# A change to a kernel

A Trainium2 kernel in Tile. Each change is traced through the code before it is run; then its result is given, and at the end why.

## The inputs

From the reference program:

~~~python
D_MODEL = 1024
BATCH = 1
SEQ = 256
DEPTH = 2
CHUNK = 64
SSD_HEAD_DIM = 64
SSD_WIDTH = D_MODEL // 2
SSD_HEADS = SSD_WIDTH // SSD_HEAD_DIM
SSD_GROUPS = 2
SSD_HPG = SSD_HEADS // SSD_GROUPS
SSD_STATE = 64
SSD_CONV = 4
SSD_XBC = SSD_WIDTH + 2 * SSD_GROUPS * SSD_STATE
RWKV_HEAD_DIM = 64
RWKV_WIDTH = D_MODEL // 4
RWKV_HEADS = RWKV_WIDTH // RWKV_HEAD_DIM
RWKV_DECAY_RANK = 32
RWKV_ICLR_RANK = 32
RWKV_GATE_RANK = 64
RWKV_SPLITS = [RWKV_WIDTH, RWKV_WIDTH, RWKV_WIDTH, RWKV_DECAY_RANK, RWKV_ICLR_RANK, RWKV_GATE_RANK]
RWKV_IN = sum(RWKV_SPLITS)
RWKV_GN_EPS = 64e-5
GLA_VALUE_DIM = 64
GLA_WIDTH = D_MODEL // 4
GLA_HEADS = GLA_WIDTH // GLA_VALUE_DIM
GLA_KEY_DIM = GLA_VALUE_DIM // 2
GLA_QK_WIDTH = GLA_HEADS * GLA_KEY_DIM
GLA_GATE_RANK = 16
GLA_GATE_TEMP = 16.0
MIX_WIDTH = SSD_WIDTH + RWKV_WIDTH + GLA_WIDTH
IN_SPLITS = [SSD_WIDTH, SSD_XBC, SSD_HEADS, RWKV_IN, GLA_QK_WIDTH, GLA_QK_WIDTH, GLA_WIDTH, GLA_WIDTH, GLA_GATE_RANK]
N_GROUPS = 4
~~~

The reference program's inputs, by name, type and shape:

~~~text
x: float32 [1, 256, 1024]
ln_in_g: float32 [1024]
ln_in_b: float32 [1024]
w_in: float32 [2, 1024, 2968]
ssd_conv_w: float32 [2, 4, 768]
ssd_conv_b: float32 [2, 768]
ssd_dt_bias: float32 [2, 8]
ssd_a_log: float32 [2, 8]
ssd_d: float32 [2, 8]
ssd_norm_g: float32 [2, 512]
rwkv_mu: float32 [2, 896]
rwkv_w0: float32 [2, 256]
rwkv_w2: float32 [2, 32, 256]
rwkv_a0: float32 [2, 256]
rwkv_a2: float32 [2, 32, 256]
rwkv_g2: float32 [2, 64, 256]
rwkv_k_k: float32 [2, 256]
rwkv_k_a: float32 [2, 256]
rwkv_r_k: float32 [2, 4, 64]
rwkv_ln_g: float32 [2, 256]
rwkv_ln_b: float32 [2, 256]
gla_w_a2: float32 [2, 16, 128]
gla_b_a: float32 [2, 128]
gla_norm_g: float32 [2, 256]
w_out: float32 [2, 1024, 1024]
ln1_g: float32 [2, 1024]
ln1_b: float32 [2, 1024]
moe_w_rg: float32 [2, 1024, 4]
moe_b_rg: float32 [2, 4]
moe_w_re: float32 [2, 1024, 32]
moe_b_re: float32 [2, 32]
moe_w_gate: float32 [2, 32, 1024, 512]
moe_w_up: float32 [2, 32, 1024, 512]
moe_w_down: float32 [2, 32, 512, 1024]
ln2_g: float32 [2, 1024]
ln2_b: float32 [2, 1024]
~~~

## The kernel

This version passes the check below. Parts that the changes do not touch are left out, as marked.

~~~python
import math
from contextlib import ExitStack, nullcontext
import concourse.bass as bass
import concourse.tile as tile
from concourse import mybir
from concourse.bass import ds
from concourse._compat import with_exitstack
F32 = mybir.dt.float32
F32R = mybir.dt.float32r
I32 = mybir.dt.int32
AF = mybir.ActivationFunctionType
OP = mybir.AluOpType
AX = mybir.AxisListType
L, T, D = 2, 256, 1024
N_IN = 2968
NE, FF = 32, 512
CAP = 64
NR = 5
NH = 10
PB = dict(r=3, d=3, s=2)
WB = dict(x=13, r=27, d=9, s=7, sh=4)
PRI = ("r", "side", "s", "g", "d")
LS = 2.0
GO = 0
CAP_R = 2.5
KW = 1.0
DL = 2.0
NA = 3
GR = 2
KINDS = ("xxxx", "xxxx", "rrrr", "rrrr", "rrrr", "R", "R", "R", "R", "R", "H", "H", "H", "H", "H",
         "rrrd", "ddds", "dsss", "xxxx", "xxxx", "rrrr", "rrrr", "rrrr")
ISSUE = ((5, 6, 0, 1, 7, 2, 3, 4, 8, 15, 9, 10, 11, 12, 13, 14, 16), (18, 20, 19, 21, 22))
ZT = "r"
ZZ = "r"
COLS = dict(r=(1288, 256), v=(1800, 256), bc=(1024, 256), x0=(512, 256), x1=(768, 256), gg=(2696, 256), z0=(0, 256),
            z1=(256, 256), gk=(2312, 128), gv=(2440, 256))
ORDER = ("r", "v", "bc", "x0", "x1", "gk", "gv", "gg", "z0", "z1")
OUTS = (0, 1, 2, 3)
RA = (1, 1, 1, 1)
RB_ = (0, 0, 1, 1)
PR = 0
XG = (0, 1, 2)
LX = 1
WE = 1
SP = 2
FIRST = "lrq"
FT = "ddds"
Q2 = ("xxxx", "xxxx", "xxxx", "rrrr", "rrrr", "rrrr", "rrrr")
QT = ("rrrr",) * 4
TAIL = 9
FRONT = 1
SMB = 1
LNEXP = "natural_log_exp_and_others"
SUBV = 2
SV = 4
QO = (1, 0, 0, 1)
# ... lines 57 to 60 left out
for _n, _c in [("cw", 24), ("cb", 6), ("sng", 4), ("mu", 7), ("w0", 2), ("a0", 2), ("kk", 2),
# ... lines 62 to 68 left out
for _n, _c in [("ident", 128), ("eps", 6), ("sel", 8), ("ones", 128), ("strict", 128), ("blk", 128), ("rmask", 128),
               ("iota", 64), ("big", 72), ("cen", 128), ("aid", 128), ("sel16", 8)]:
    CC[_n] = _o
    _o += _c
NCC = _o
for _n, _c in [("m384", 384), ("neg", 128), ("lev", 384), ("lev1T", 64), ("id64", 64)]:
    CC[_n] = _o
    _o += _c
NCM = _o
NC0 = 142
@with_exitstack
def hybrid_trunk(ctx, tc, x, w_in, w_sm, pp, sw, rows, w_r, lnv, cst, w_out,
                 w_gate, w_up, w_down, out, dbg=None, stages=None):
    nc = tc.nc
    const = ctx.enter_context(tc.tile_pool(name="const", bufs=1))
    ring = ctx.enter_context(tc.tile_pool(name="ring", bufs=NR))
    hring = ctx.enter_context(tc.tile_pool(name="hring", bufs=NH))
    wk = ctx.enter_context(tc.tile_pool(name="wk", bufs=1))
    sm = ctx.enter_context(tc.tile_pool(name="sm", bufs=SMB))
    psp = ctx.enter_context(tc.tile_pool(name="psp", bufs=8, space=bass.MemoryType.PSUM))
    def shaped(t, shape):
        n = 1
        for s in shape:
            n *= s
        v = t[:, 0:n]
        if len(shape) == 2:
# ... lines 95 to 100 stand in the diff
        t = tag or cur[0]
        t = "r" if t == "x" else t
        return shaped(psp.tile([128, 512], F32, tag="ps_" + t, name="ps", bufs=PB[t]), shape)
    def w512(*shape, name="w", tag=None):
        t = tag or cur[0]
        return shaped(wk.tile([128, 512], F32, tag="w_" + t, name=name, bufs=WB[t]), shape)
    def w256(*shape, name="w", tag=None):
        t = (tag or cur[0]) + "h"
        return shaped(wk.tile([128, 264], F32, tag="w_" + t, name=name, bufs=WB[t]), shape)
    def quarters(name, tag=None):
        return [[w512(512, name=name, tag=tag) for n in range(2)] for t in range(2)]
    def small(n, name, bufs=None, dt=F32):
        return sm.tile([128, n], dt, tag=name, name=name, bufs=bufs)
    mm = nc.tensor.matmul
    tabs = {AF.Tanh, AF.Silu, AF.Exp, AF.Ln}
    last_t = [None]
    def chain_t(i):
        if last_t[0] is not None:
            after(i, last_t[0])
        last_t[0] = i
    def act(out, in_, func, **kw):
        i = nc.scalar.activation(out, in_, func, **kw)
        if func in tabs:
            chain_t(i)
        return i
    def tables(name):
# ... lines 127 to 130 left out
    V = nc.vector
    G = nc.gpsimd
    flat = lambda a: a.rearrange("p a b -> p (a b)")
# ... lines 134 to 150 left out
    def constants(l, i, k):
# ... lines 152 to 154 left out
        elif i == 1:
# ... lines 156 to 159 left out
        elif i == 2:
# ... lines 161 to 166 left out
    def c(name, n=None, off=0):
        o = CC[name] + off
        return C[:, o:o + n]
    ident = c("ident", 128)
# ... lines 171 to 173 left out
    cen = c("cen", 128)
    eps_kk, eps_gn, eps_rms, eps_ln, one_c, mhalf = (c("eps", 1, i) for i in range(6))
    HS = [slice(0, 64), slice(64, 128)]
# ... lines 177 to 188 left out
    def norm_stats(h, t):
# ... lines 190 to 195 left out
        V.bn_aggr(out=mv, in_=flat(stv))
        i = V.tensor_scalar(rs[:, 0:1], mv[:, 1:2], 1e-5, None, op0=OP.add)
        scaled[0] = i
        powed[0] = G.tensor_tensor(out=rs[:, 1:2], in0=rs[:, 0:1], in1=mhalf, op=OP.pow)
# ... lines 200 to 209 left out
    def setup():
        for l in range(L):
            G.tensor_scalar(DP[:, l, 0:7], p_(l, "mu", 0, 7), -1.0, 1.0, op0=OP.mult, op1=OP.add)
            G.tensor_scalar(DP[:, l, 7:11], p_(l, "w0", 0, 4), 0.5, None, op0=OP.mult)
            G.tensor_scalar(DP[:, l, 11:13], p_(l, "ka", 0, 2), 0.5, None, op0=OP.mult)
            for o, n, k in ((15, "D", 4), (19, "sng", 4), (23, "gng", 2)):
                G.tensor_scalar(DP[:, l, o:o + k], p_(l, n, 0, k), 0.5, None, op0=OP.mult)
            G.tensor_scalar(DP[:, l, 13:15], p_(l, "ka", 0, 2), -0.5, 1.0, op0=OP.mult, op1=OP.add)
    last_x = [None, None]
    rows_gb = []
    def transposed(src, h, g, b, between):
        pt = [ps(2, 256, tag="rrrs"[kq]) for kq in range(4)]
        st = [norm_stats(src, t) for t in range(2)]
        for t in range(2):
            normalize(src, h, t, st[t])
            for k in range(8):
                nc.tensor.transpose(pt[k // 2][:, k % 2, t * 128:(t + 1) * 128],
                                    h[t][k // 4][:, (k % 4) * 128:(k % 4 + 1) * 128], ident)
        o, hi, lo = ([w512(2, 256, name=n, tag=t) for kq in range(4)] for n, t in (("xT", "r"), ("xh", "x"), ("xl", "x")))
        def evac(kq):
            for a in range(2):
                k = kq * 2 + a
                if kq % 2:
                    V.tensor_scalar(o[kq][:, a], pt[kq][:, a], g[:, k:k + 1], b[:, k:k + 1], op0=OP.mult, op1=OP.add)
                else:
                    act(o[kq][:, a], pt[kq][:, a], AF.Identity, scale=g[:, k:k + 1], bias=b[:, k:k + 1])
        def parts(kq):
            if kq % 2:
                last_x[kq // 2] = act(hi[kq].bitcast(F32R), o[kq], AF.Copy)
            else:
                V.tensor_copy(out=hi[kq].bitcast(F32R), in_=o[kq])
            (G if kq in XG else V).tensor_tensor(out=lo[kq].bitcast(F32R), in0=o[kq], in1=hi[kq], op=OP.subtract)
# ... lines 242 to 247 left out
        return [(hi[k // 2][:, k % 2].bitcast(F32R), lo[k // 2][:, k % 2].bitcast(F32R)) for k in range(8)]
    def affine(h, gi):
        for n in range(2):
            for i, op in ((0, OP.mult), (1, OP.add)):
# ... lines 252 to 254 left out
                for t in range(2):
                    G.tensor_tensor(out=h[t][n], in0=h[t][n], in1=r, op=op)
                yield
    def bcast_rows():
# ... lines 259 to 264 left out
        for n in range(2):
            rows_gb.append([w512(512, name="lnv", tag="x") for i in range(2)])
            for i in range(2):
# ... lines 268 to 270 left out
                act(rows_gb[n][i], p, AF.Copy)
    def finish(h, rows):
# ... lines 273 to 288 left out
        after(G.tensor_tensor(out=o[0][1], in0=o[0][1], in1=rows[1][0], op=OP.mult), powed[0])
        i = shifted(0, 0, V)
        after(scaled_(1, 1), i)
        G.tensor_tensor(out=o[0][1], in0=o[0][1], in1=rows[1][1], op=OP.add)
# ... lines 293 to 300 left out
    def split(w, eng=None):
        n = w.shape[1:]
        hi = shaped(hring.tile([128, 1024], F32, tag="wh", name="whi"), n)
        i = act(hi.bitcast(F32R), w, AF.Copy)
# ... lines 305 to 308 left out
        if eng is None:
            eng = G if nsub[0] % SUBV == 0 and nsub[0] > SV else V
        lo = shaped(hring.tile([128, 1024], F32, tag="wh", name="wlo"), n)
        i = eng.tensor_tensor(out=lo.bitcast(F32R), in0=w, in1=hi, op=OP.subtract)
        if eng is V and normed[0] is not None:
            after(i, normed[0])
        return hi.bitcast(F32R), lo.bitcast(F32R)
    def mm3(out, lhs, rhs, start, stop):
        mm(out, lhsT=lhs[0], rhs=rhs[0], start=start, stop=False)
        mm(out, lhsT=lhs[0], rhs=rhs[1], start=False, stop=False)
        mm(out, lhsT=lhs[1], rhs=rhs[0], start=False, stop=stop)
# ... lines 320 to 339 left out
    def load_rows(src, kind):
        k, n = src.shape[0] // 128, src.shape[1]
# ... lines 342 to 361 left out
    class Weights:
        def __init__(self, l):
            self.w, self.wp, self.k = {}, {}, {}
            nsub[0] = 0
            for i, (n, o, k) in enumerate([("lrq", 2056, 256), ("k", 1544, 256)] + [(n, *COLS[n]) for n in ORDER]):
                v, k = load_in(l, o, k)
                self.w[n] = v.rearrange("p (k c) -> p k c", k=8)
                constants(l, i, self.k)
            for i in OUTS:
                v = slot().rearrange("p (k c) -> p k c", k=2)
                nc.sync.dma_start(out=v, in_=w_out[l, i * 256:(i + 1) * 256, :].rearrange("(k p) c -> p k c", p=128))
                self.w[i] = v
            self.order = [(n, m) for n in self.w for m in range(1 if n == "gk" else 2)]
        def ahead(self, n, eng=None):
            while self.order and len(self.wp) < n:
                n_, m = self.order.pop(0)
                w = self.w[n_]
                self.wp[n_, m] = split(w[:, m] if isinstance(n_, int) else w[:, m * 4:(m + 1) * 4] if n_ == "gv"
                                       else w[:, :, m * 128:(m + 1) * 128], eng)
        def parts(self, nm, m):
            while (nm, m) not in self.wp:
                self.ahead(len(self.wp) + 1)
            r = self.wp.pop((nm, m))
            self.ahead(NA)
            return r
    def mixer(l, h, xT, gi, W, WR):
        clock, blocked = [0.0], set()
        class Shared(dict):
            def __setitem__(self, k, v):
                dict.__setitem__(self, k, v)
                at[k] = clock[0] + DL
                blocked.clear()
        at = {}
# ... lines 395 to 401 stand in the diff
        def proj(nm, nm_=2):
            p = ps(2, 256)
            for m in range(nm_):
                wp = W.parts(nm, m)
                if nm == FIRST and m == 0:
                    for j, (a, b) in enumerate(((0, 0), (1, 0), (0, 1))):
                        for k in range(8):
                            mm(p[:, m, :], lhsT=wp[a][:, k], rhs=xT[k][b], start=(j + k == 0), stop=(j + k == 9))
                    yield 2.6, 0, 1
                    continue
                for k in range(8):
                    mm3(p[:, m, :], [a[:, k] for a in wp], xT[k], k == 0, k == 7)
                    if k % GR == GR - 1:
                        yield 0.33 * GR, 0, 1
            return p
        mu = lambda i: p_(l, "mu", i)
        om = lambda i: DP[:, l, i:i + 1]
        def shift(dst, p, i):
# ... lines 420 to 426 stand in the diff
            p = yield from proj("lrq")
            if SP == 1:
                yield from small_proj()
            carry = w512(8, 64, name="carry")
            G.memset(carry, 1.0)
            G.memset(carry[:, :, 0:1], 0.0)
            lr = w512(256, name="lr")
            shift(lr, p[:, 0, :], 6)
            qT = w256(256, name="qT", tag="s")
            act(qT, p[:, 1, :], AF.Copy, scale=32.0 ** -0.5)
            sh["qT"] = qT
            act(lr[0:32], lr[0:32], AF.Tanh)
            act(lr[64:128], lr[64:128], AF.Tanh, scale=0.5)
            V.tensor_scalar(lr[64:128], lr[64:128], 0.5, 0.5, op0=OP.mult, op1=OP.add)
            kk_ = w512(8, 64, name="kraw")
            p = yield from proj("k")
            if SP == 2:
                yield from small_proj()
            for q in range(2):
                shift(q2(kk_)[:, q], p[:, q], 2 + q)
            yield 0, 0
            pw, pa, pg = ps(2, 256), ps(2, 256), ps(2, 256)
            for q in range(2):
                mm(pw[:, q], lhsT=SW[0:32, q * 128:(q + 1) * 128], rhs=lr[0:32])
                mm(pa[:, q], lhsT=SW[32:64, q * 128:(q + 1) * 128], rhs=lr[32:64])
                mm(pg[:, q], lhsT=SW[64:128, q * 128:(q + 1) * 128], rhs=lr[64:128])
# ... lines 453 to 456 left out
                act(ath[:, q], pa[:, q], AF.Tanh, scale=0.5, bias=DP[:, l, 9 + q:10 + q])
            tables(LNEXP)
            gr = w512(2, 256, name="gr")
            act(gr, pg, AF.Copy)
            kn = w512(8, 64, name="kn")
            for q in range(2):
                V.tensor_scalar(q2(kn)[:, q], q2(kk_)[:, q], p_(l, "kk", q), None, op0=OP.mult)
            sq = w512(8, 64, name="sq")
            act(sq, kn, AF.Square)
            V.tensor_scalar(cw, cw, -0.5 * CDEC, -0.5 * CDEC, op0=OP.mult, op1=OP.add)
            cs = w512(8, 64, name="cs")
            V.tensor_tensor_scan(flat(cs), flat(carry), flat(cw), 0.0, op0=OP.mult, op1=OP.add)
            yield 2.6, 1
            pn = ps(8, 64)
            mm(pn, lhsT=blk, rhs=sq)
            ecw = w512(8, 64, name="ecw")
            act(ecw, cs, AF.Exp)
            en = w512(8, 64, name="en")
            act(en, cs, AF.Exp, scale=-1.0)
            rn = w512(8, 64, name="rn")
            act(rn, pn, AF.Ln, bias=eps_kk)
            act(rn, rn, AF.Exp, scale=-0.5)
            f = w512(2, 256, name="f")
            for q in range(2):
                V.tensor_scalar(f[:, q], ath[:, q], DP[:, l, 11 + q:12 + q], DP[:, l, 13 + q:14 + q],
                                op0=OP.mult, op1=OP.add)
# ... lines 483 to 588 stand in the diff
                                           op0=OP.mult, op1=OP.mult)
                pbn = ps(8, 64)
                mm(pbn, lhsT=blk, rhs=rkk)
                V.tensor_tensor(out=vv, in0=pbn, in1=vv, op=OP.mult)
                lg = w512(8, 64, name="lg")
                for q in range(2):
                    V.tensor_scalar(q2(lg)[:, q], gr[:, q], p_(l, "lng", q), None, op0=OP.mult)
                    V.scalar_tensor_tensor(gr[:, q], q2(vv)[:, q], p_(l, "lnb", q), gr[:, q], op0=OP.add, op1=OP.mult)
                sh["lg"], sh["bg"] = lg, gr
                yield 0.9, 2
# ... lines 599 to 664 stand in the diff
            S = [None, N.rearrange("p (q c) t -> p q c t", q=2)[:, :, 0, :]]
            for cc in (1, 2):
                p = ps(2, 64)
                sn = small(128, "sn", bufs=2).rearrange("p (q t) -> p q t", q=2)
                for q in range(2):
                    u = q * 4 + cc
                    for hs in HS:
                        mm(p[hs, q, :], lhsT=M0[hs, u, :], rhs=S[cc][hs, q, :])
                    V.scalar_tensor_tensor(sn[:, q], S[cc][:, q], ecw[:, u, 63:64], N[:, u, :], op0=OP.mult, op1=OP.add)
                V.tensor_tensor(out=sn, in0=p, in1=sn, op=OP.add)
                S.append(sn)
                yield 0.5, 1
            py = ps(8, 64)
# ... lines 678 to 684 stand in the diff
            sq = w512(8, 64, name="sq")
            act(sq, py, AF.Square)
            yield 2.8, 0.8
            p = ps(8, 64)
            mm(p, lhsT=blk, rhs=sq)
            rn = w512(8, 64, name="rn")
            act(rn, p, AF.Ln, scale=1.0 / 64, bias=eps_gn)
            act(rn, rn, AF.Exp, scale=-0.5)
            y = w512(8, 64, name="y")
            V.tensor_tensor(out=y, in0=py, in1=rn, op=OP.mult)
            V.tensor_tensor(out=y, in0=y, in1=sh["lg"], op=OP.mult)
            V.tensor_tensor(out=gr, in0=q2(y), in1=sh["bg"], op=OP.add)
            dump("yr", gr)
            yield 0.9, 2
            sh["o2"] = gr
        def small_proj():
            pd = ps(256)
            for k in (0, 4):
                for j in range(2):
                    for g in range(4):
                        mm(pd[32 * g:32 * g + 32], lhsT=W.k["wsm"][:, k + g], rhs=xT[k + g][j].bitcast(F32),
                           start=(k + j == 0), stop=(k + j == 5))
            dga = w256(256, name="dga", tag="s")
            V.tensor_copy(out=dga, in_=pd)
            sh["dga"] = dga
            yield 1.5, 0, 1
        def conv(p, j0):
            a = w512(2, 256, name="cv")
            for m in range(2):
                w = lambda k: p_(l, "cw", (j0 + m) * 4 + k)
                act(a[:, m], p[:, m], AF.Identity, scale=w(3), bias=p_(l, "cb", j0 + m))
# ... lines 716 to 724 left out
        def dense():
            aff = affine(h, gi)
            for i, nm in enumerate(ORDER):
                if i + 10 == PR:
                    RT.extend(shifts(l, WR))
                if nm == "gv":
                    pv = ps(2, 256)
                    wv = [W.parts("gv", m) for m in range(2)]
# ... lines 733 to 738 left out
                    act(vg, pv, AF.Copy)
# ... lines 740 to 743 left out
                if nm == "gk":
                    sh["kT"] = kT = w512(256, name="kT", tag="r")
                    act(kT, p[:, 0, :], AF.Copy)
                elif nm in "rv":
# ... lines 748 to 750 left out
                elif nm in ("bc", "x0", "x1"):
# ... lines 752 to 758 left out
        def prep():
            pt = ps(2, 8)
            for t in range(2):
                mm(pt[:, t, :], lhsT=sh["dga"][:, t * 128:(t + 1) * 128], rhs=c("sel16", 8))
# ... lines 763 to 767 left out
            G.memset(adt, 0.0)
            V.tensor_tensor(out=xd, in0=pt, in1=ROWS[:, l, None, 0:8].to_broadcast([128, 2, 8]), op=OP.add)
# ... lines 770 to 783 left out
            V.scalar_tensor_tensor(adt[:, :, 0:8], dt, -1.0, ea[:, None, :].to_broadcast([128, 2, 8]), op0=OP.mult, op1=OP.mult)
# ... lines 785 to 794 left out
            act(cr[0:32].bitcast(F32R), pr[0:32], AF.Copy)
# ... lines 796 to 807 left out
            G.memset(cum[:, 0:1], 0.0)
            V.tensor_tensor_scan(cum[:, 1:257], one_c.to_broadcast([128, 256]), zz, 0.0, op0=OP.mult, op1=OP.add)
# ... lines 810 to 813 left out
            V.tensor_tensor(out=Q, in0=cum[:, 1:257].rearrange("p (b i) -> p b i", b=8),
                            in1=rb[:, :, None].to_broadcast([128, 8, 32]), op=OP.subtract)
            act(Q, Q, AF.Exp)
            for hd in range(4):
                hs = slice(hd * 32, hd * 32 + 32)
# ... lines 819 to 827 left out
        def ssd():
# ... lines 829 to 832 left out
            for g in range(2):
                gs = HS[g]
# ... lines 835 to 844 left out
            for t in range(2):
                p = ps(8, 64)
                for j in range(4):
                    nc.tensor.transpose(flat(p[:, 2 * j:2 * j + 2]), xs[j // 2][:, j % 2, t * 128:(t + 1) * 128], ident)
                a = w512(8, 64, name="xdt")
                V.tensor_tensor(out=a, in0=p, in1=dt[:, t, :, None].to_broadcast([128, 8, 64]), op=OP.mult)
# ... lines 851 to 854 left out
            for i in range(4):
                p = ps(2, 256)
                for hh in range(2):
                    hd = 2 * i + hh
                    mm(p[:, hh], lhsT=SEL[:, hd:hd + 1].to_broadcast([64, 128]).bitcast(F32R), rhs=cr[0:64].bitcast(F32R))
# ... lines 860 to 869 left out
                if i % 2 == 0:
                    py = ps(2, 256)
                    ya = w512(2, 256, name="ya")
                    ys.append(ya)
                for a, b, t, s0, s1 in ((0, 0, 0, True, True), (128, 128, 0, True, False), (128, 256, 1, False, True)):
                    for hh, hs in enumerate(HS):
                        mm(py[hs, i % 2, a:a + 128], lhsT=xdt[t][:, 2 * i + hh, :], rhs=es[hh][:, b:b + 128], start=s0, stop=s1)
                V.scalar_tensor_tensor(ya[:, i % 2], xs[i // 2][:, i % 2], DP[:, l, 15 + i:16 + i], py[:, i % 2], op0=OP.mult, op1=OP.add)
# ... lines 878 to 898 left out
        def linear():
# ... lines 900 to 903 left out
            for bg in range(3):
# ... lines 905 to 909 left out
                V.tensor_tensor(out=t, in0=t, in1=kT[:, None, 0:n].to_broadcast([128, nb, n]), op=OP.mult)
# ... lines 911 to 914 left out
            for bg, (b0, j) in enumerate(((0, 0), (4, 0), (4, 1))):
                p = ps(4, 4, 32)
                for i in range(4):
                    mm(flat(p[:, i]), lhsT=KB[b0 + i][:, j * 128:(j + 1) * 128], rhs=flat(QD[b0 // 4][:, i]))
                mo = 128 * (bg % 2)
                for i in range(4):
                    o = mo + i * 32
                    V.tensor_tensor(out=st[bg][:, :, i * 32:i * 32 + 32], in0=p[:, i],
                                    in1=m384[:, None, o:o + 32].to_broadcast([128, 4, 32]), op=OP.mult)
# ... lines 924 to 926 left out
            for i in range(2):
                for j, (a, t, s0, s1) in enumerate(((0, 0, True, True), (128, 0, True, False), (128, 1, False, True))):
                    for hd in (2 * i, 2 * i + 1):
                        mm(po_[HS[hd % 2], i, a:a + 128], lhsT=vg[:, t, hd * 64:hd * 64 + 64], rhs=st[j][:, hd, :], start=s0, stop=s1)
            yg = w512(2, 256, name="yg")
            act(yg, po_, AF.Copy)
# ... lines 933 to 936 left out
        def linear_out():
# ... lines 938 to 940 left out
            mm(flat(p), lhsT=blk, rhs=flat(sq))
# ... lines 942 to 951 left out
        def out_proj(a, n0):
# ... lines 953 to 955 left out
            if i == 2:
                F.extend([ps(512, tag=FT[2 * t + n]) for n in range(2)] for t in range(2))
                for n in range(2):
                    mm(F[1][n], lhsT=ident, rhs=h[1][n], start=True, stop=False)
            wp = [W.parts(n0, m) for m in range(2)]
            hi, lo = w512(2, 256, name="yh"), w512(2, 256, name="yl")
            act(hi.bitcast(F32R), a, AF.Copy)
            V.tensor_tensor(out=lo.bitcast(F32R), in0=a, in1=hi, op=OP.subtract)
            ap = [hi.bitcast(F32R), lo.bitcast(F32R)]
            for t in range(2):
                for n in range(2):
# ... lines 967 to 972 left out
                    elif i == 1 or i == 3 and t == 0:
# ... lines 974 to 980 left out
        def attend():
# ... lines 982 to 989 left out
            elif GO == 1:
# ... lines 991 to 1003 left out
        while streams:
# ... lines 1005 to 1023 left out
            credit = credit - d[0] if q[1] == "r" and len(d) == 2 else min(CAP_R, credit + KW * d[0])
            q[3] = clock[0] + LS * d[1]
        cur[0] = "x"
        return [h[0], F[1]], RT
    def shifts(l, WR):
        g1, b1 = p_(l, "g1", 0, 8), p_(l, "b1", 0, 8)
        raw, br = w512(512, name="braw", tag="s"), w512(512, name="brow", tag="s")
        one = w256(128, name="one", tag="s")
        V.tensor_copy(out=one.bitcast(F32R), in_=ones)
        G.memset(raw, 0.0)
# ... lines 1034 to 1037 left out
        act(br.bitcast(F32R), raw, AF.Copy, scale=ALPHA)
# ... lines 1039 to 1041 left out
        G.tensor_tensor(out=bw, in0=WR, in1=b1[:, :, None].to_broadcast([128, 8, 36]), op=OP.mult)
        lb = small(36, "lb")
        V.tensor_reduce(out=lb, in_=bw.rearrange("p k c -> p c k"), axis=AX.X, op=OP.add)
        pw = ps(36)
        mm(pw, lhsT=ones, rhs=lb)
        lb = small(36, "lb")
        V.tensor_tensor(out=lb, in0=pw, in1=ROWS[:, l, 16:52], op=OP.add)
        V.tensor_tensor(out=WR, in0=WR, in1=g1[:, :, None].to_broadcast([128, 8, 36]), op=OP.mult)
        aid = c("aid", 128)
        ag = [w512(4, 128, name="ag", tag="s") for n in range(2)]
        for n in range(2):
            G.tensor_tensor(out=ag[n], in0=aid[:, None, :].to_broadcast([128, 4, 128]),
                            in1=g1[:, 4 * n:4 * n + 4, None].to_broadcast([128, 4, 128]), op=OP.mult)
        return lb, ag, br.bitcast(F32R), one.bitcast(F32R)
    def moe(l, src, early, WR, RT):
# ... lines 1057 to 1059 left out
        def turn(t):
            pT = [ps(4, 128, tag="sr"[n]) for n in range(2)]
            for n in range(2):
                for k in range(4):
                    nc.tensor.transpose(pT[n][:, k], h[t][n][:, k * 128:(k + 1) * 128], ident)
            return pT
        lb, ag, br, one = RT
        acc = [[ps(512, tag="s" if t * n else "d") for n in range(2)] for t in range(2)]
        def logits(t, n, p):
# ... lines 1069 to 1071 left out
            else:
                act(a, p, AF.Copy)
# ... lines 1074 to 1092 left out
        for t in range(2):
            for n in range(2):
                act(zh[t][n].bitcast(F32R), h[t][n], AF.Copy)
                G.tensor_tensor(out=zl[t][n].bitcast(F32R), in0=h[t][n], in1=zh[t][n], op=OP.subtract)
        zp = [[[a.bitcast(F32R) for a in r] for r in z] for z in (zh, zl)]
        def first_max(v, u, n, off, nm):
            run = small(u * n, nm + "r").rearrange("p (u n) -> p u n", u=u)
            V.tensor_tensor_scan(flat(run), c("big", u * n, off), flat(v), -3e38, op0=OP.min, op1=OP.max)
            yield
            top = small(u * (n + 1), nm + "t").rearrange("p (u n) -> p u n", u=u)
            G.memset(top[:, :, 0:1], 0.0)
            V.tensor_tensor(out=top[:, :, 1:n + 1], in0=run, in1=run[:, :, n - 1:n].to_broadcast([128, u, n]), op=OP.is_equal)
# ... lines 1105 to 1108 left out
        def group():
            gm, og = yield from first_max(lgG, 2, 4, 64, "g")
            ge = small(8, "ge").rearrange("p (t n) -> p t n", t=2)
            V.tensor_tensor(out=ge, in0=lgG, in1=gm[:, :, None].to_broadcast([128, 2, 4]), op=OP.subtract)
# ... lines 1113 to 1115 left out
            V.tensor_reduce(out=gw, in_=ge, axis=AX.X, op=OP.add)
# ... lines 1117 to 1120 left out
            V.tensor_tensor(out=gww, in0=og, in1=gw[:, :, None].to_broadcast([128, 2, 4]), op=OP.mult)
# ... lines 1122 to 1138 left out
        ou = og.rearrange("p t g -> p (t g)")[:, :, None].to_broadcast([128, 8, 8])
        SE = small(64, "SE").rearrange("p (u e) -> p u e", e=8)
        V.tensor_tensor(out=SE, in0=o1, in1=o2, op=OP.add)
        V.tensor_tensor(out=SE, in0=SE, in1=ou, op=OP.mult)
# ... lines 1143 to 1149 left out
        def gates():
# ... lines 1151 to 1158 left out
            i = V.tensor_tensor(out=o1, in0=o1, in1=w1[:, :, None].to_broadcast([128, 8, 8]), op=OP.mult)
            after(i, oh_)
            V.tensor_tensor(out=o2, in0=o2, in1=q[:, :, None].to_broadcast([128, 8, 8]), op=OP.mult)
# ... lines 1162 to 1167 left out
            V.tensor_reduce(out=cnt, in_=pn, axis=AX.X, op=OP.max)
# ... lines 1169 to 1171 left out
        iota = c("iota", 64)[:, None, :].to_broadcast([128, 4, 64])
# ... lines 1173 to 1181 left out
        for t in range(2):
            for n in range(2):
                i = mm(acc[t][n], lhsT=one[HS[n]], rhs=br[HS[n]], start=True, stop=False)
# ... lines 1185 to 1212 left out
        def gather(ep):
# ... lines 1214 to 1216 left out
            for t in range(2):
                oh_ = V.tensor_tensor(out=oh[:, t], in0=iota,
                                in1=RM[:, t, 2 * ep:2 * ep + 4, None].to_broadcast([128, 4, 64]), op=OP.is_equal)
# ... lines 1220 to 1236 left out
        def up(ep, Wg, Wu):
# ... lines 1238 to 1240 left out
            for t in range(2):
                nc.tensor.transpose(pgt[:, t * 128:(t + 1) * 128], ohp[t], ident)
# ... lines 1243 to 1258 left out
            pt = ps(4, 128)
            for j in range(4):
                nc.tensor.transpose(pt[:, j, :], hh[:, j * 128:(j + 1) * 128], ident)
            hT = w512(4, 128, name="hT", tag="s")
            act(hT, pt, AF.Copy)
            return hT, gT.bitcast(F32R), gs
        def down(ep, Wd, hT, gT, gs):
            last = ep == NE // 2 - 1
            py = [None, None]
            for i in range(2 if last else 1):
                for n in range(2):
                    if i == 0:
                        py[n] = ps(512)
                    for k in (2 * i, 2 * i + 1) if last else range(4):
                        for j in range(2):
                            mm(py[n][j * 64:j * 64 + 64], lhsT=hT[:, k, j * 64:j * 64 + 64],
# ... lines 1275 to 1278 left out
                    act(yh.bitcast(F32R), py[n], AF.Copy, scale=gs)
                    V.scalar_tensor_tensor(yl.bitcast(F32R), py[n], gs, yh, op0=OP.mult, op1=OP.subtract)
                    for t in range(2):
                        for k, v in enumerate((yh, yl)):
# ... lines 1283 to 1287 left out
        for ep in range(NE // 2):
# ... lines 1289 to 1293 left out
            elif ep == NE // 2 - 1:
# ... lines 1295 to 1308 left out
    def overflow(l, zp, hs, RM, GA, cnti):
        v = nc.values_load(cnti[0:1, 0:1], min_val=0, max_val=T)
        with tc.If(v > CAP):
# ... lines 1312 to 1317 left out
            with tc.For_i(0, NE, 1) as e:
                for base in (64, 128, 192):
# ... lines 1320 to 1328 left out
                    for t in range(2):
                        nc.tensor.transpose(pgt[0:nb, t * 128:(t + 1) * 128], gh[:, t], ident)
# ... lines 1331 to 1352 left out
                    pt = ps(4, nb)
                    for j in range(4):
                        nc.tensor.transpose(pt[:, j, :], hh[0:nb, j * 128:(j + 1) * 128], ident[0:nb, 0:nb])
                    hT = w512(4, nb, name="shT", tag="s")
                    V.tensor_copy(out=hT, in_=pt)
                    for n in range(2):
                        py = ps(512)
                        for k in range(4):
                            wt = w512(512, name="swt", tag="r")
                            nc.sync.dma_start(out=wt, in_=w_down[l, ds(e, 1), k * 128:(k + 1) * 128, n * 512:(n + 1) * 512].rearrange("o p f -> p (o f)"))
                            mm(py[0:nb], lhsT=hT[:, k, :], rhs=wt, start=(k == 0), stop=(k == 3))
                        yy = w512(512, name="syy", tag="s")
                        V.tensor_copy(out=yy[0:nb], in_=py[0:nb])
# ... lines 1366 to 1377 left out
    src, h, gi, W = xin, xin, 0, Weights(0)
    def between():
        if l > 0:
            W.ahead(WE, V)
    for l in range(L):
# ... lines 1383 to 1388 left out
        F, RT = mixer(l, h, xT, gi, W, WR)
# ... lines 1390 to 1396 left out
        if l + 1 < L:
            W = Weights(l + 1)
# ... lines 1399 to 1401 left out
def _layout(inp):
# ... lines 1403 to 1433 left out
    def put(n, v):
        cst[:, CC[n]:CC[n] + v.shape[1]] = v
    i, j = np.arange(128)[:, None], np.arange(128)[None, :]
    put("ident", i == j)
# ... lines 1438 to 1445 left out
    put("rmask", np.concatenate([s < t, s <= t], axis=1))
    lev = lambda a_, b_, n: (a_ // (2 * n) == b_ // (2 * n)) & (a_ // n % 2 == 1) & (b_ // n % 2 == 0)
    put("lev", np.concatenate([lev(s, t, 2 ** n) for n in range(6)], axis=1))
    put("lev1T", lev(t, s, 1))
    put("id64", s == t)
    put("iota", 1 + t + 0 * s)
    put("cen", (i == j) - (i // 64 == j // 64) / 64.0)
# ... lines 1453 to 1460 left out
def kernel(**inputs):
# ... lines 1462 to 1467 left out
    args = [nc.dram_tensor(f"in_{n}_dram", arrays[n].shape, _mybir.dt.from_np(arrays[n].dtype),
# ... lines 1469 to 1474 left out
~~~

## The check

Each version is built for the chip and then run in the instruction-level simulator with its race detector on. The run must end, and the outputs must be finite and agree with the reference within bounds. A version can fail by a data race, a semaphore race, a deadlock, NaN or inf, wrong values, a read of memory that it has not written, or a refusal by the build. The simulator fills memory that was never written with NaN and refuses most reads of bytes that still belong to an earlier tile. Tile gives a tile its slot at its first write; tiles of one tag take their slots in the order in which the code first writes them, while other ready work may be reordered; a deadlock over slots is found when the kernel is built.

## Change 1, to the kernel above

~~~diff
--- before.py
+++ after.py
@@ -95,6 +95,8 @@
             v = v.rearrange("p (a b) -> p a b", a=shape[0])
         elif len(shape) == 3:
             v = v.rearrange("p (a b c) -> p a b c", a=shape[0], b=shape[1])
+        elif len(shape) == 4:
+            v = v.rearrange("p (a b c d) -> p a b c d", a=shape[0], b=shape[1], c=shape[2])
         return v
     cur = ["x"]
     def ps(*shape, tag=None):
@@ -395,7 +397,7 @@
         sh = Shared()
         SW = W.k["sw"]
         m384, tri, neg = W.k[0][:, 0:384], W.k[0][:, 0:128], W.k[0][:, 384:512]
-        lev1T, id64 = W.k[1][:, 384:448], W.k[1][:, 448:512]
+        id64 = W.k[1][:, 448:512]
         QD = [w512(4, 4, 32, name="QD", tag="r") for b in range(2)]
         for b in range(2):
             G.memset(QD[b], 0.0)
@@ -420,7 +422,6 @@
             act(dst, p, AF.Copy, scale=om(i))
             V.scalar_tensor_tensor(dst[:, 1:256], p[:, 0:255], mu(i), dst[:, 1:256], op0=OP.mult, op1=OP.add)
         q2 = lambda a: a.rearrange("p (q c) t -> p q (c t)", q=2)
-        units = [(u, hs) for u in range(8) for hs in HS]
         def rwkv():
             if SP == 0:
                 yield from small_proj()
@@ -483,106 +484,112 @@
             V.tensor_scalar(ath, ath, 0.5, 0.5, op0=OP.mult, op1=OP.add)
             sh["B"] = True
             V.tensor_tensor(out=kn, in0=kn, in1=rn, op=OP.mult)
-            AR = [w512(4, 2, 64, name="AR") for g in range(2)]
+            AR = [w512(2, 2, 2, 64, name="AR") for g in range(2)]
+            ar = lambda hs, b, c_, i: AR[c_ // 2][hs, c_ % 2, i, b]
+            cb = lambda v, g: v.rearrange("p (b c) t -> p c b t", b=2)[:, 2 * g:2 * g + 2]
             bh = w512(8, 64, name="bh")
             V.tensor_tensor(out=bh, in0=kn, in1=ath.rearrange("p q (c t) -> p (q c) t", c=4), op=OP.mult)
             V.tensor_tensor(out=bh, in0=bh, in1=en, op=OP.mult)
             for g in range(2):
-                us = slice(4 * g, 4 * g + 4)
-                V.scalar_tensor_tensor(AR[g][:, :, 0, 1:64], kn[:, us, 1:64], -1.0, ecw[:, us, 0:63],
+                V.scalar_tensor_tensor(AR[g][:, :, 0, :, 1:64], cb(kn, g)[:, :, :, 1:64], -1.0, cb(ecw, g)[:, :, :, 0:63],
                                        op0=OP.mult, op1=OP.mult)
-                V.tensor_scalar(AR[g][:, :, 0, 0:1], kn[:, us, 0:1], -1.0, None, op0=OP.mult)
+                V.tensor_scalar(AR[g][:, :, 0, :, 0:1], cb(kn, g)[:, :, :, 0:1], -1.0, None, op0=OP.mult)
             yield 0.9, 4.5
-            aT = w512(8, 64, name="aT")
-            Tm = w512(8, 64, name="Tm")
-            TT = w512(8, 64, name="TT")
-            X = w512(8, 64, name="X")
+            aT = w512(4, 2, 64, name="aT")
+            Tm = w512(4, 2, 64, name="Tm")
+            TT = w512(4, 2, 64, name="TT")
             rm0 = c("rmask", 64)[:, None, :].to_broadcast([128, 8, 64])
-            lev = lambda s: W.k[1][:, None, 64 * s:64 * s + 64].to_broadcast([128, 8, 64])
+            lev = lambda s, n: W.k[1][:, None, 64 * s:64 * s + 64].to_broadcast([128, n, 64])
             idb = id64[:, None, :].to_broadcast([128, 8, 64])
-            lev1b = lev1T[:, None, :].to_broadcast([128, 8, 64])
+            o8 = lambda v: v.rearrange("p c b t -> p (c b) t")
+            cbs = [(c_, b) for c_ in range(4) for b in range(2)]
+            def turned(copy):
+                p = ps(4, 128)
+                for c_ in range(4):
+                    nc.tensor.transpose(p[:, c_], flat(Tm[:, c_]), ident)
+                copy(out=TT.rearrange("p c a t -> p c (a t)"), in_=p)
+            acopy = lambda out, in_: act(out, in_, AF.Copy)
             pb = ps(8, 64)
-            for u, hs in units:
-                mm(pb[hs, u, :], lhsT=AR[u // 4][hs, u % 4, 0, :], rhs=bh[hs, u, :])
-            V.tensor_tensor(out=X, in0=pb, in1=lev(0), op=OP.mult)
-            V.tensor_tensor(out=Tm, in0=X, in1=idb, op=OP.add)
+            for c_, b in cbs:
+                for hs in HS:
+                    mm(pb[hs, 2 * c_ + b], lhsT=ar(hs, b, c_, 0), rhs=bh[hs, 4 * b + c_])
+            V.tensor_tensor(out=o8(Tm), in0=pb, in1=lev(0, 8), op=OP.mult)
+            V.tensor_tensor(out=o8(Tm), in0=o8(Tm), in1=idb, op=OP.add)
             yield 1.6, 0
             pb = ps(8, 64)
-            for u, hs in units:
-                mm(pb[hs, u, :], lhsT=bh[hs, u, :], rhs=AR[u // 4][hs, u % 4, 0, :])
-            V.tensor_tensor(out=aT, in0=pb, in1=rm0, op=OP.mult)
-            V.tensor_tensor(out=TT, in0=aT, in1=lev1b, op=OP.mult)
-            V.tensor_tensor(out=TT, in0=TT, in1=idb, op=OP.add)
-            yield 1.6, 2
+            for c_, b in cbs:
+                for hs in HS:
+                    mm(pb[hs, 2 * c_ + b], lhsT=bh[hs, 4 * b + c_], rhs=ar(hs, b, c_, 0))
+            V.tensor_tensor(out=o8(aT), in0=pb, in1=rm0, op=OP.mult)
+            yield 1.6, 1.2
             kp = w512(8, 64, name="kp")
             V.tensor_tensor(out=kp, in0=kk_, in1=f.rearrange("p q (c t) -> p (q c) t", c=4), op=OP.mult)
             kh = w512(8, 64, name="kh")
             V.tensor_tensor(out=kh, in0=kp, in1=en, op=OP.mult)
-            RB = [[w512(4, 2, 64, name="RB") for g in range(2)] for j in range(2)]
-            PV = [w512(8, 64, name="PV") for j in range(2)]
-            KR = w512(8, 64, name="KR")
-            AZ = [w512(4, 2, 64, name="AZ") for g in range(2)]
-            bc4 = lambda a, hs: a[hs][:, None, :].to_broadcast([64, 4, 64])
+            RB = [[w512(4, 2, 64, name="RB") for a in range(2)] for b in range(2)]
+            BK = [w512(4, 2, 64, name="BK") for b in range(2)]
+            PV = [w512(4, 2, 64, name="PV") for b in range(2)]
+            KR = [w512(4, 64, name="KR") for a in range(2)]
+            AZ = [w512(2, 2, 2, 64, name="AZ") for g in range(2)]
             rm1 = c("rmask", 64, 64)
-            eend = ecw[:, :, 63:64].to_broadcast([128, 8, 64])
+            bc4 = lambda v, hs: v[hs][:, None, :].to_broadcast([hs.stop - hs.start, 4, 64])
+            ALL = slice(0, 128)
+            def ends(x, pos):
+                for b in range(2):
+                    us = slice(4 * b, 4 * b + 4)
+                    G.tensor_tensor(out=BK[b][:, :, (b + pos) % 2], in0=x[:, us],
+                                    in1=ecw[:, us, 63:64].to_broadcast([128, 4, 64]), op=OP.mult)
             def side():
-                p = ps(8, 64)
-                for u, hs in units:
-                    mm(p[hs, u, :], lhsT=AR[u // 4][hs, u % 4, 0, :], rhs=ident[hs, hs])
+                p = ps(4, 128)
+                for c_ in range(4):
+                    nc.tensor.transpose(p[:, c_], flat(AR[c_ // 2][:, c_ % 2, 0]), ident)
                 for g in range(2):
-                    act(AZ[g][:, :, 0, :], p[:, 4 * g:4 * g + 4], AF.Copy)
-                yield 1.6, 0
+                    act(AZ[g][:, :, :, 0], p[:, 2 * g:2 * g + 2].rearrange("p c (a t) -> p c a t", a=2), AF.Copy)
+                yield 0.5, 0
                 yield from need("rr")
                 rr = sh["rr"]
-                pb = ps(8, 64)
                 for g in range(2):
-                    V.tensor_tensor(out=AR[g][:, :, 1, :], in0=rr[:, 4 * g:4 * g + 4], in1=ecw[:, 4 * g:4 * g + 4],
-                                    op=OP.mult)
-                for u, hs in units:
-                    mm(pb[hs, u, :], lhsT=bh[hs, u, :], rhs=AR[u // 4][hs, u % 4, 1, :])
-                for g in range(2):
-                    for j, hs in enumerate(HS):
-                        V.tensor_tensor(out=RB[j][g][hs, :, 1, :], in0=pb[hs, 4 * g:4 * g + 4], in1=bc4(rm1, hs), op=OP.mult)
-                G.tensor_tensor(out=bh, in0=bh, in1=eend, op=OP.mult)
+                    V.tensor_tensor(out=AR[g][:, :, 1], in0=cb(rr, g), in1=cb(ecw, g), op=OP.mult)
+                for a in range(2):
+                    pb = ps(4, 64)
+                    for c_, b in cbs:
+                        mm(pb[HS[b], c_], lhsT=bh[HS[a], 4 * b + c_], rhs=ar(HS[a], b, c_, 1))
+                    for b, hs in enumerate(HS):
+                        V.tensor_tensor(out=RB[b][a][hs, :, 1], in0=pb[hs], in1=bc4(rm1, hs), op=OP.mult)
+                ends(bh, 0)
                 yield 1.6, 1
-                for g in range(2):
-                    us = slice(4 * g, 4 * g + 4)
+                for a in range(2):
                     pk = ps(4, 2, 64)
-                    for i in range(4):
-                        for j, hs in enumerate(HS):
-                            mm(flat(pk[HS[1 - j], i]), lhsT=kh[hs, g * 4 + i, :], rhs=flat(AR[g][hs, i]))
-                    V.tensor_tensor(out=KR[:, us], in0=pk[:, :, 0, :], in1=rm0[:, us], op=OP.mult)
-                    for j, hs in enumerate(HS):
-                        ht = HS[1 - j]
-                        V.tensor_tensor(out=RB[j][g][ht, :, 1, :], in0=pk[ht, :, 1, :], in1=bc4(rm1, ht), op=OP.mult)
-                G.tensor_tensor(out=kh, in0=kh, in1=eend, op=OP.mult)
-                yield 4, 1.5
+                    for c_, b in cbs:
+                        mm(pk[HS[1 - b], c_], lhsT=kh[HS[a], 4 * b + c_], rhs=AR[c_ // 2][HS[a], c_ % 2, :, b])
+                    V.tensor_tensor(out=KR[a], in0=pk[:, :, 0], in1=bc4(c("rmask", 64), ALL), op=OP.mult)
+                    for b in range(2):
+                        ht = HS[1 - b]
+                        V.tensor_tensor(out=RB[b][a][ht, :, 1], in0=pk[ht, :, 1], in1=bc4(rm1, ht), op=OP.mult)
+                ends(kh, 1)
+                yield 2.3, 1.5
                 yield from need("vv")
                 vv = sh["vv"]
-                p = ps(8, 64)
-                for u in range(8):
-                    for j, hs in enumerate(HS):
-                        mm(p[HS[1 - j], u, :], lhsT=vv[hs, u, :], rhs=cen[hs, hs])
-                for j in range(2):
-                    act(PV[j][HS[1 - j]], p[HS[1 - j]], AF.Copy)
-                yield 1.6, 1.2
-                p = ps(8, 64)
-                for u in range(8):
-                    for j, hs in enumerate(HS):
-                        ht = HS[1 - j]
-                        mm(p[hs, u, :], lhsT=KR[ht, u, :], rhs=PV[j][ht, u, :])
+                p = ps(4, 128)
+                for c_, b in cbs:
+                    mm(p[HS[1 - b], c_], lhsT=vv[:, 4 * b + c_], rhs=cen)
+                for b in range(2):
+                    act(PV[b][HS[1 - b]].rearrange("p c a t -> p c (a t)"), p[HS[1 - b]], AF.Copy)
+                yield 1.2, 1.2
+                p = ps(4, 2, 64)
+                for c_, b in cbs:
+                    for a in range(2):
+                        mm(p[HS[b], c_, a], lhsT=KR[a][HS[1 - b], c_], rhs=PV[b][HS[1 - b], c_, a])
                 for g in range(2):
-                    act(AZ[g][:, :, 1, :], p[:, 4 * g:4 * g + 4], AF.Copy)
+                    act(AZ[g][:, :, :, 1], p[:, 2 * g:2 * g + 2], AF.Copy)
                 yield 1.6, 1
-                for g in range(2):
-                    pt = [ps(4, 64) for j in range(2)]
-                    for i in range(4):
-                        for a, b in ((bh, 0), (kh, 1)):
-                            for j, hs in enumerate(HS):
-                                mm(pt[j][HS[(j + b) % 2], i, :], lhsT=a[hs, g * 4 + i, :], rhs=ident[hs, hs])
-                    for j in range(2):
-                        act(RB[j][g][:, :, 0, :], pt[j], AF.Copy)
-                    yield 1.6, 1
+                for b in range(2):
+                    p = ps(4, 2, 64)
+                    for c_ in range(4):
+                        nc.tensor.transpose(flat(p[:, c_]), flat(BK[b][:, c_]), ident)
+                    for a in range(2):
+                        act(RB[b][a][:, :, 0], p[:, :, a], AF.Copy)
+                    yield 0.5, 1
                 rkk = w512(8, 64, name="rkk")
                 for q in range(2):
                     V.scalar_tensor_tensor(q2(rkk)[:, q], q2(rr)[:, q], p_(l, "rk", q), q2(kp)[:, q],
@@ -599,66 +606,67 @@
                 sh["side"] = True
             streams.append(["side", "r", side(), clock[0]])
             for s in range(1, 5):
-                X = w512(8, 64, name="X")
-                p = ps(8, 64)
-                for u, hs in units:
-                    mm(p[hs, u, :], lhsT=aT[hs, u, :], rhs=Tm[hs, u, :])
-                V.tensor_tensor(out=X, in0=p, in1=lev(s), op=OP.mult)
-                yield 1.6, 1
-                p1 = ps(8, 64)
-                for u, hs in units:
-                    mm(p1[hs, u, :], lhsT=TT[hs, u, :], rhs=X[hs, u, :])
-                V.tensor_tensor(out=Tm, in0=p1, in1=Tm, op=OP.add)
-                yield 1.6, 0
-                p2 = ps(8, 64)
-                for u, hs in units:
-                    mm(p2[hs, u, :], lhsT=X[hs, u, :], rhs=TT[hs, u, :])
-                V.tensor_tensor(out=TT, in0=p2, in1=TT, op=OP.add)
-                yield 1.6, 1
+                X = w512(2, 4, 64, name="X")
+                for a, hs in enumerate(HS):
+                    p = ps(4, 64)
+                    for c_, b in cbs:
+                        mm(p[HS[b], c_], lhsT=aT[hs, c_, b], rhs=Tm[hs, c_, b])
+                    V.tensor_tensor(out=X[:, a], in0=p, in1=lev(s, 4), op=OP.mult)
+                turned(acopy)
+                yield 2.0, 0.6
+                for b, hs in enumerate(HS):
+                    p = ps(4, 64)
+                    for c_ in range(4):
+                        for a in range(2):
+                            mm(p[HS[a], c_], lhsT=TT[hs, c_, a], rhs=X[hs, a, c_])
+                    V.tensor_tensor(out=Tm[:, :, b], in0=p, in1=Tm[:, :, b], op=OP.add)
+                yield 1.6, 0.6
             lo, hi = ([slice(b, b + 32) for b in o] for o in ((0, 64), (32, 96)))
-            X = w512(8, 64, name="X")
-            p = ps(8, 64)
-            for u in range(8):
-                for j in range(2):
-                    mm(p[hi[j], u, 0:32], lhsT=aT[lo[j], u, 32:64], rhs=Tm[lo[j], u, 0:32])
-            for j in range(2):
-                V.tensor_copy(out=X[hi[j], :, 0:32], in_=p[hi[j], :, 0:32])
-            yield 0.8, 1
-            p = ps(8, 64)
-            for u in range(8):
-                for j in range(2):
-                    mm(p[lo[j], u, 0:32], lhsT=X[hi[j], u, 0:32], rhs=TT[hi[j], u, 32:64])
-            for j in range(2):
-                V.tensor_copy(out=TT[lo[j], :, 32:64], in_=p[lo[j], :, 0:32])
+            X = w512(2, 4, 64, name="X")
+            for a in range(2):
+                p = ps(4, 64)
+                for c_, b in cbs:
+                    mm(p[hi[b], c_, 0:32], lhsT=aT[lo[a], c_, b, 32:64], rhs=Tm[lo[a], c_, b, 0:32])
+                for b in range(2):
+                    V.tensor_copy(out=X[hi[b], a, :, 0:32], in_=p[hi[b], :, 0:32])
+            turned(acopy)
+            yield 1.2, 0.6
+            p = ps(4, 2, 64)
+            for c_, b in cbs:
+                for a in range(2):
+                    mm(p[lo[b], c_, a, 0:32], lhsT=X[hi[b], a, c_, 0:32], rhs=TT[hi[b], c_, a, 32:64])
+            for b in range(2):
+                V.tensor_copy(out=TT[lo[b], :, :, 32:64], in_=p[lo[b], :, :, 0:32])
             yield 0.8, 1
             yield from need("side")
-            PQ = w512(8, 64, name="PQ")
+            PQ = w512(4, 2, 64, name="PQ")
             for g in range(2):
-                us = slice(4 * g, 4 * g + 4)
-                p = ps(4, 2, 64)
-                for i in range(4):
-                    for hs in HS:
-                        mm(flat(p[hs, i]), lhsT=TT[hs, g * 4 + i, :], rhs=flat(AZ[g][hs, i]))
-                copy = V.tensor_copy if g == 0 else lambda out, in_: act(out, in_, AF.Copy)
-                copy(out=PQ[:, us], in_=p[:, :, 0, :])
-                for j, hs in enumerate(HS):
-                    copy(out=PV[j][hs, us], in_=p[hs, :, 1, :])
+                p = ps(2, 2, 2, 64)
+                for i in range(2):
+                    for b, hs in enumerate(HS):
+                        for a in range(2):
+                            mm(flat(p[hs, i, a]), lhsT=TT[hs, 2 * g + i, a], rhs=flat(AZ[g][hs, i, a]))
+                copy = V.tensor_copy if g == 0 else acopy
+                copy(out=PQ[:, 2 * g:2 * g + 2], in_=p[:, :, :, 0])
+                for b, hs in enumerate(HS):
+                    copy(out=PV[b][hs, 2 * g:2 * g + 2], in_=p[hs, :, :, 1])
             yield 2.3, 0.8
             GT = w512(8, 64, name="GT")
             M0 = w512(8, 64, name="M0")
-            for g in range(2):
+            for b, hs in enumerate(HS):
                 p = ps(4, 2, 64)
-                for i in range(4):
-                    for j, hs in enumerate(HS):
-                        mm(flat(p[hs, i]), lhsT=PQ[hs, g * 4 + i, :], rhs=flat(RB[j][g][hs, i]))
-                us = slice(4 * g, 4 * g + 4)
-                V.tensor_tensor(out=GT[:, us], in0=p[:, :, 1, :], in1=AR[g][:, :, 1, :], op=OP.add)
-                act(M0[:, us], p[:, :, 0, :], AF.Copy)
+                for c_ in range(4):
+                    for a in range(2):
+                        mm(flat(p[HS[a], c_]), lhsT=PQ[hs, c_, a], rhs=flat(RB[b][a][hs, c_]))
+                us = slice(4 * b, 4 * b + 4)
+                for g in range(2):
+                    V.tensor_tensor(out=GT[:, us][:, 2 * g:2 * g + 2], in0=p[:, 2 * g:2 * g + 2, 1], in1=AR[g][:, :, 1, b], op=OP.add)
+                act(M0[:, us], p[:, :, 0], AF.Copy)
             yield 2.3, 0
             p = ps(8, 64)
             for u in range(8):
-                for j, hs in enumerate(HS):
-                    mm(p[hs, u, :], lhsT=RB[j][u // 4][:, u % 4, 0, :], rhs=PV[j][:, u, :])
+                for a, hs in enumerate(HS):
+                    mm(p[hs, u], lhsT=RB[u // 4][a][:, u % 4, 0], rhs=PV[u // 4][:, u % 4, a])
             N = w512(8, 64, name="N")
             act(N, p, AF.Copy)
             yield 1.6, 1
@@ -678,7 +686,7 @@
             for u in range(8):
                 g, cc = u // 4, u % 4
                 for j, hs in enumerate(HS):
-                    mm(py[hs, u, :], lhsT=PV[j][:, u, :], rhs=RB[j][g][:, cc, 1, :], start=True, stop=(cc == 0))
+                    mm(py[hs, u, :], lhsT=PV[g][:, cc, j], rhs=RB[g][j][:, cc, 1], start=True, stop=(cc == 0))
                 for j, hs in enumerate(HS):
                     if cc:
                         mm(py[hs, u, :], lhsT=S[cc][hs, g, :], rhs=GT[hs, u, :], start=False, stop=True)
~~~

### Trace

1. The hunks, in order.
   - `shaped` gains a four-factor case.
   - `lev1T` and `units` go.
   - `AR` becomes (c, kind, b, t), 2·2·2·64 = 512 words.
   - `aT`, `Tm` and `TT` become (4,2,64). The early `X` goes.
   - `BK` (two tiles) is new, and `KR` becomes two tiles of (4,64). `PV`, `RB` and `AZ` are re-indexed.
   - `side` uses full transposes.
   - The inverse loop swaps the p2 update for `turned`.
   - The last level, `PQ`, `GT`/`M0`, `N` and `py` follow the new indices.
   - Tags `w_r` (27 slots) and `ps_r` (3 banks) are touched. No semaphores are written by hand.

2. Names. `ar`, `cb`, `o8`, `cbs`, `turned`, `acopy` and `ALL` are all defined before use. `bc4` now takes the slice length: 64 for `HS`, 128 for `ALL`. The printed code after the diff does not use `units` or `lev1T`. The left-out lines are not judged. `flat` expects "p a b", and `Tm[:, c_]`, `BK[b][:, c_]`, `AR[...][:, c_ % 2, 0]` and `AZ[g][hs, i, a]` are all of that rank.

3. First write of `AR`. `cb(kn, g)` turns unit 4b+c into [c, b]. For g=1 it takes c=2,3, and `AR[1][:, :, 0, :, 1:64]` is [128,2,2,63], as are both inputs. Column 0 comes from `tensor_scalar`. Is the third free dimension legal? The Trainium skill's SBUF page gives an operand a 4-D tensor layout, and its page on DVE scalar operands speaks of three 3-D patterns for the two-tensor form. Three free dimensions fit, provided the partition is carried apart, as the channel count is. Kind 0 is complete before any matmul reads it.

4. `Tm` and `aT`. For c_=0, b=1, `pb[hs, 1]` takes `ar(hs,1,0,0)` against `bh[hs, 4]`, the old unit 4. For c_=3, b=1, slot 7 takes unit 7. `o8(Tm)` merges (c b) with strides 128 and 64, which is contiguous. Partition half a and column (c,b) hold A[t,s] for head (b,a). `aT` holds the swapped product masked with rm0. `Tm` starts as masked A plus the identity, as before.

5. `turned`: the input at c is [(a,t), (b,s)] and the output is [(b,s), (a,t)]. So `TT[hs_b, c, a]` is the transpose of head (b,a). Who writes `TT` before its first read? `turned(acopy)` at s=1, over all 512 words, before the second product. That closes the loss of the old initial value.

6. Loop trips. At s=1, a=0, the output `p[HS[b], c_]` is A·T for head (b,0). It is placed on half b, and `X[:, 0]` takes it masked with lev(1). Then for b=0, `p[HS[a], c_]` uses `TT[HS[0], c_, a]` and `X[HS[0], a, c_]`, giving T·X on half a. It is added to `Tm[:, :, 0]`. Could b=0's update of `Tm` spoil b=1? The b=1 products read `TT` and `X`, not `Tm`, and its add touches column b=1 only. At s=4 the pattern is the same, and the mask index 64·4..320 lies within 384.

7. Last level. After s=4, `turned` refreshes `TT` with both 32-blocks. `X[hi[b], a, :, 0:32]` is A21·T11, taken from `aT[lo[a], c_, b, 32:64]` and `Tm[lo[a], c_, b, 0:32]`. The following product uses `X[hi[b], a, c_, 0:32]` and `TT[hi[b], c_, a, 32:64]`. It gives (T22·X)ᵀ, written to `TT[lo[b], :, :, 32:64]`. `X` is only partly written, but only the written rows and columns are read. Both PSUM reads also stay within `hi`/`lo` rows and columns 0:32.

8. Row tiles. The PSUM page says that TensorE writes of two row tiles of one tiling mode into one bank and quadrant collide. Where row half and output half differ, is a bank shared by both row halves in one quadrant?
   - Loop X: one `p` per a, rows `HS[a]` only.
   - Update: one `p` per b.
   - Last level: one `p` per a.
   - `side` pb and pk: one per a.
   - `GT`/`M0`: one per b.
   - `KR`×`PV`: row half 1-b goes only to quadrants of b. The `TT` patch takes rows `hi[b]` only to `lo[b]`, and `PQ` has row and output halves equal.

   Every quadrant of every bank sees one row tile. The loops are split exactly along this line.

9. `side` operands.
   - `AZ[.., 0]`: the transpose gives rows (b,t) and columns (a,channel), copied to [c,a]. That matches `flat(AZ[g][hs_b,i,a])`.
   - `BK[b]`: bh sits at index b and kh at 1-b. After the transpose bh lies on `HS[b]` and kh on `HS[1-b]`. `RB[b][a][:, :, 0]` gets `p[:, :, a]`, both halves.
   - `RB[..,1]`: `HS[b]` rows come from pb and `HS[1-b]` rows from pk. Full.
   - `pk` uses `AR[..][HS[a], c_ % 2, :, b]`, [64,2,64]. Kind 1 is written from `rr` first, for both g.
   - `PV[b][HS[1-b]]`: `vv[:, 4b+c]` against all of `cen`. Its off-diagonal 64-blocks are zero, so both heads are centred apart.
   - `KR[a][HS[1-b], c_]` meets `PV[b][HS[1-b], c_, a]` on the same partitions, and its mask s<t is the old rm0.

10. GpSimd. `ends` reads `x` and `ecw` and writes `BK`, all in SBUF. `bh` and `kh` are no longer overwritten, so the earlier reads have no new hazard. All eight (b, pos) slots of c-groups are written before the transposes, which follow both `ends` calls in code.

11. Assembly. `PQ[:, 2g:2g+2]` takes `p[:, :, :, 0]`. `PV[b][hs]` gets index 1 after the side stream's reads, behind `need("side")`. `GT[:, us][:, 2g:2g+2]` is unit 4b+2g.., matching `AR[g][:, :, 1, b]`. Four adds cover eight units. `N` at u=5 uses `RB[1][a][:, 1, 0]` and `PV[1][:, 1, a]`. `py` does likewise with j as a. Correct heads and chunks.

12. Slots. Every new `ps_r` tile is consumed before the next pair is opened and before a yield, so three banks suffice in code order. For `w_r`, visible or likely holders when `PV` is first written are:
    - QD 2, kT, gr, ecw, the constant tiles `W.k[0]` and `W.k[1]`: 7
    - AR 2, aT, Tm, TT, X, kp: 7
    - AZ 2, RB 4, BK 2, KR 2, PV 2: 12

    The total is 26; `bh` and `kh` are dead by then. The old form stood at 25, with bh and kh still held, one KR and no BK. The limit is 27. At the `KR` writes the count is 25, with kh alive and PV absent. Whether left-out tiles under tag r (ZT and ZZ are "r", and those are the late z projections) overlap this window is not printed. The risk stays open.

13. Step 12's peak is one above the passing version and just under the bound. The changed yield costs also move the interleaving of streams, but `need` still guards `rr`, `vv` and `side`.

14. Weighing. No index, coverage or row-tile fault appears. The riskiest new access is the cross-half product `mm(p[HS[b], c_], lhsT=aT[hs, c_, b], ...)`, closed by `p = ps(4, 64)` inside the loop over a. The remaining danger is a slot deadlock in `w_r`, possible only through unseen tiles. The forecast is a pass.

Verdict before the run: it passes the check (chance of passing: 77 in 100).

### Result

The version was refused by the build.

~~~text
AssertionError: scalar_tensor_tensor: in0 lowers to [[512, 128], [64, 2], [256, 2], [1, 63]], which has 3 free dimensions of more than one element; the compiler back end takes at most two besides the partition dimension (contiguous dimensions merge: slice or rearrange the operand so that they do, or issue one scalar_tensor_tensor per outer index) (the compiler back end: "ScalarTensorTensor instruction requires 2D or 3D inputs")
  line 1480, in kernel: hybrid_trunk(tc, *args, out)
  line 1397, in hybrid_trunk: F, RT = mixer(l, h, xT, gi, W, WR)
  line 1022, in mixer: d = next(q[2])
  line 494, in rwkv: V.scalar_tensor_tensor(AR[g][:, :, 0, :, 1:64], cb(kn, g)[:, :, :, 1:64], -1.0, cb(ecw, g)[:, :, :, 0:63],
~~~

## Trying a fix

The build refuses `scalar_tensor_tensor` because `in0` keeps three free dimensions, where this instruction takes two. `cb(kn, g)` turns unit 4b+c into [c, b]: c steps 64 words and b steps 256, so the two cannot merge (2·64 is not 256). The slice `1:64` leaves 63 of 64 words, which gives `[64, 2], [256, 2], [1, 63]` behind the partition pair `[512, 128]`. The change set this off by replacing the `us` slice with `cb`. Step 3 of the trace took the two-tensor form's three dimensions for this instruction too. A repair must drop one dimension: fixing b leaves c and t in all three operands and keeps the new `AR` layout. The neighbouring `tensor_scalar` has one column, hence two dimensions. The other printed `scalar_tensor_tensor` calls do not use `cb`.

~~~diff
--- before.py
+++ after.py
@@ -492,6 +492,7 @@
             V.tensor_tensor(out=bh, in0=bh, in1=en, op=OP.mult)
             for g in range(2):
-                V.scalar_tensor_tensor(AR[g][:, :, 0, :, 1:64], cb(kn, g)[:, :, :, 1:64], -1.0, cb(ecw, g)[:, :, :, 0:63],
-                                       op0=OP.mult, op1=OP.mult)
+                for b in range(2):
+                    V.scalar_tensor_tensor(AR[g][:, :, 0, b, 1:64], cb(kn, g)[:, :, b, 1:64], -1.0, cb(ecw, g)[:, :, b, 0:63],
+                                           op0=OP.mult, op1=OP.mult)
                 V.tensor_scalar(AR[g][:, :, 0, :, 0:1], cb(kn, g)[:, :, :, 0:1], -1.0, None, op0=OP.mult)
             yield 0.9, 4.5
~~~

Each call now has operands of two c-groups by 63 words, and the four calls cover the same elements once, with column 0 still written beside them. No tile or slot is added. Two risks were hidden by the early refusal: the `tensor_tensor` with `cb(rr, g)` and `cb(ecw, g)` keeps three free dimensions, which its three 3-D patterns should hold, and the `w_r` count stands near 26 of 27 with some tiles unseen. A pass is likelier than not. Chance of passing: 74 in 100.

The patched version passed the check.

The run confirms that the build accepts the two-dimensional operands and that the results agree; the patched version was not run on a chip. The patch cures the fault for the check, adds no order and keeps the new layout, giving up only the single call per g. The product of `cb(rr, g)` and `cb(ecw, g)` also passed unchanged, so nothing there needs mending. That the `w_r` slots suffice is shown for this version only. The try's "2·64 is not 256" takes c as the inner dimension. In the lowered operand b is the inner one, so the test is c's step of 64 against 2·256, and it fails as well.

## Why change 1 failed

The rule that decides the case comes from the build's message: it limits `scalar_tensor_tensor` to two free dimensions of more than one element, counted after contiguous ones merge. Before the change, `kn[:, us, 1:64]` walked four consecutive units in one dimension and their words in another, and that protected these lines. The `tensor_tensor` here is not held to this limit: it passed with `cb(rr, g)`, whose three free dimensions do not merge either.

On a chip. The build refuses this version, so no program exists and nothing reaches a chip.

The trace in hindsight. Step 3 stood on the failing line and asked the right question: "Is the third free dimension legal?" Its answer came from pages on other things. The 4-D layout is the general operand form, and the three 3-D patterns belong to the two-tensor form. Neither gives the limit of `scalar_tensor_tensor`, which takes a scalar beside its two tensors. For `tensor_tensor` three free dimensions did pass, so the fault lay in carrying that limit over to another instruction.

Step 8 ends with "Every quadrant of every bank sees one row tile". That does not hold for `py`: the products with `PV[g][:, cc, j]` take all 128 rows and those with `S[cc][hs, g, :]` take 64, into the same quadrants. The code before the change did the same.

Step 10 speaks of "all eight (b, pos) slots". There are four such pairs, each over four chunks.

Step 14 closes with "The remaining danger is a slot deadlock in `w_r`". The refusal was another danger, and it came first. The patched version then passed, with no deadlock over slots.

To carry over. When a layout change puts a permuted view such as `cb` into `scalar_tensor_tensor`, write each operand as step and count pairs, merge what is contiguous, and require at most two free dimensions above one element. Neither a general 4-D operand layout nor the limit of `tensor_tensor` proves that this instruction accepts three.
